# Reordering of the mixer's input projections, so that one pool block goes first and all value and gate blocks precede the convolutions, with slots, groups and the schedules of ScalarE, VectorE and TensorE rearranged to match

A Trainium2 kernel in raw Bass, reviewed for correctness before it was run.

## The reference

~~~python
import jax
import jax.numpy as jnp
from jax import lax
import numpy as np
D_MODEL = 1024
BATCH = 1
SEQ = 256
DEPTH = 2
DEC_BATCH = 8
DEC_SEQ = 8
PAST_LEN = 2048
PAGE_SIZE = 128
N_META = 16
MIX_WIDTH = D_MODEL
POOL_WIDTH = MIX_WIDTH // 2
CONV_WIDTH = MIX_WIDTH - POOL_WIDTH
POOL_WINDOWS = (2, 4, 8, 16)
N_POOL_GROUPS = len(POOL_WINDOWS)
POOL_GROUP = POOL_WIDTH // N_POOL_GROUPS
POOL_BUF = max(POOL_WINDOWS) - 1
CONV_KERNEL = 31
CONV_BUF = CONV_KERNEL - 1
IN_COLS = POOL_WIDTH + 2 * CONV_WIDTH
D_FF = ((8 * D_MODEL // 3 + 255) // 256) * 256
N_EXPERTS = 8
TOP_K = 2
EXPERT_FF = 7 * D_MODEL // 2
N_DENSE = (DEPTH + 1) // 2
N_MOE = DEPTH // 2
RMS_EPS = 1e-6
LN_EPS = 1e-5
kernel_name = 'hybrid_pool_conformer_conv_decoder_step'
def _rmsnorm(x, g):
    xf = x.astype(jnp.float32)
    y = xf * lax.rsqrt(jnp.mean(xf * xf, axis=-1, keepdims=True) + RMS_EPS)
    return (y * g.astype(jnp.float32)).astype(x.dtype)
def _layernorm(x, g, b):
    xf = x.astype(jnp.float32)
    mu = jnp.mean(xf, axis=-1, keepdims=True)
    var = jnp.mean(jnp.square(xf - mu), axis=-1, keepdims=True)
    y = (xf - mu) * lax.rsqrt(var + LN_EPS)
    return (y * g.astype(jnp.float32) + b.astype(jnp.float32)).astype(x.dtype)
def _pool_mixer(u_past, u_new, start_pos, w_grp, scale):
    n_past = u_past.shape[1]
    ext = jnp.concatenate([u_past.astype(u_new.dtype), u_new], axis=1)
    length = ext.shape[1]
    cs = jnp.cumsum(ext.astype(jnp.float32), axis=1)
    cs0 = jnp.pad(cs, ((0, 0), (1, 0), (0, 0)))
    rows = jnp.arange(n_past, length)
    pos = start_pos + rows
    pooled = []
    for g, win in enumerate(POOL_WINDOWS):
        ch = slice(g * POOL_GROUP, (g + 1) * POOL_GROUP)
        lo = jnp.maximum(rows + 1 - win, 0)
        s = cs0[:, rows + 1, ch] - cs0[:, lo, ch]
        cnt = jnp.minimum(pos + 1, win).astype(jnp.float32)
        pooled.append(s / cnt[None, :, None])
    pooled = jnp.concatenate(pooled, axis=-1) - u_new.astype(jnp.float32)
    b, t, _ = u_new.shape
    pg = pooled.astype(u_new.dtype).reshape(b, t, N_POOL_GROUPS, POOL_GROUP)
    out = jnp.einsum('btgc,gcd->btgd', pg, w_grp).reshape(b, t, POOL_WIDTH) * scale
    return out, ext[:, length - POOL_BUF:]
def _conv_module(a_past, z, dw_w, dw_b, ln_g, ln_b, pw_w):
    v = z[..., :CONV_WIDTH] * jax.nn.sigmoid(z[..., CONV_WIDTH:])
    ext = jnp.concatenate([a_past.astype(v.dtype), v], axis=1)
    y = lax.conv_general_dilated(
        ext, dw_w[:, None, :].astype(v.dtype), window_strides=(1,), padding='VALID',
        dimension_numbers=('NWC', 'WIO', 'NWC'), feature_group_count=CONV_WIDTH) + dw_b
    y = jax.nn.silu(_layernorm(y, ln_g, ln_b))
    return y @ pw_w, ext[:, ext.shape[1] - CONV_BUF:]
def _swiglu(x, wg, wu, wd):
    return (jax.nn.silu(x @ wg) * (x @ wu)) @ wd
def _moe(x, router_w, wg, wu, wd):
    b, t, d = x.shape
    xf = x.reshape(b * t, d)
    logits = (xf @ router_w).astype(jnp.float32)
    top_val, top_idx = lax.top_k(logits, TOP_K)
    gates = jax.nn.softmax(top_val, axis=-1)
    combine = jnp.sum(jax.nn.one_hot(top_idx, N_EXPERTS, dtype=jnp.float32) * gates[..., None], axis=1)
    y = jnp.zeros((b * t, d), jnp.float32)
    for e in range(N_EXPERTS):
        y = y + combine[:, e:e + 1] * _swiglu(xf, wg[e], wu[e], wd[e]).astype(jnp.float32)
    return y.astype(x.dtype).reshape(b, t, d)
def _trunk(h, pool_pasts, conv_pasts, pool_start, norm1_g, w_in, pool_w, pool_scale, conv_dw_w, conv_dw_b,
           conv_ln_g, conv_ln_b, conv_pw_w, w_out, norm2_g, ffn_w_gate, ffn_w_up, ffn_w_down,
           router_w, moe_w_gate, moe_w_up, moe_w_down):
    new_pool, new_conv = [], []
    for l in range(DEPTH):
        hn = _rmsnorm(h, norm1_g[l])
        u = hn @ w_in[l]
        pool_out, pool_buf = _pool_mixer(pool_pasts[l], u[..., :POOL_WIDTH], pool_start, pool_w[l], pool_scale[l])
        conv_out, conv_buf = _conv_module(conv_pasts[l], u[..., POOL_WIDTH:], conv_dw_w[l], conv_dw_b[l],
                                          conv_ln_g[l], conv_ln_b[l], conv_pw_w[l])
        h = h + jnp.concatenate([pool_out, conv_out], axis=-1) @ w_out[l]
        hn = _rmsnorm(h, norm2_g[l])
        if l % 2 == 0:
            i = l // 2
            h = h + _swiglu(hn, ffn_w_gate[i], ffn_w_up[i], ffn_w_down[i])
        else:
            i = l // 2
            h = h + _moe(hn, router_w[i], moe_w_gate[i], moe_w_up[i], moe_w_down[i])
        new_pool.append(pool_buf)
        new_conv.append(conv_buf)
    return h, jnp.stack(new_pool), jnp.stack(new_conv)
def setup_inputs(seed: int = 0) -> dict:
    key = jax.random.key(seed)
    ks = jax.random.split(key, 24)
    f32 = jnp.float32
    def nrm(k, shape, scale):
        return jax.random.normal(k, shape, f32) * scale
    return {
        'x_prompt': nrm(ks[0], (BATCH, SEQ, D_MODEL), 1.0),
        'x_sample': nrm(ks[1], (DEC_BATCH, DEC_SEQ, D_MODEL), 1.0),
        'state_pool': nrm(ks[2], (DEPTH, DEC_BATCH, POOL_BUF, POOL_WIDTH), 1.0),
        'state_conv': nrm(ks[3], (DEPTH, DEC_BATCH, CONV_BUF, CONV_WIDTH), 0.5),
        'meta_tokens': nrm(ks[4], (N_META, D_MODEL), 1.0),
        'norm1_g': 1.0 + nrm(ks[5], (DEPTH, D_MODEL), 0.02),
        'w_in': nrm(ks[6], (DEPTH, D_MODEL, IN_COLS), D_MODEL ** -0.5),
        'pool_w': nrm(ks[7], (DEPTH, N_POOL_GROUPS, POOL_GROUP, POOL_GROUP), POOL_GROUP ** -0.5),
        'pool_scale': 1.0 + nrm(ks[8], (DEPTH, POOL_WIDTH), 0.02),
        'conv_dw_w': nrm(ks[9], (DEPTH, CONV_KERNEL, CONV_WIDTH), CONV_KERNEL ** -0.5),
        'conv_dw_b': nrm(ks[10], (DEPTH, CONV_WIDTH), 0.02),
        'conv_ln_g': 1.0 + nrm(ks[11], (DEPTH, CONV_WIDTH), 0.02),
        'conv_ln_b': nrm(ks[12], (DEPTH, CONV_WIDTH), 0.02),
        'conv_pw_w': nrm(ks[13], (DEPTH, CONV_WIDTH, CONV_WIDTH), CONV_WIDTH ** -0.5),
        'w_out': nrm(ks[14], (DEPTH, MIX_WIDTH, D_MODEL), MIX_WIDTH ** -0.5),
        'norm2_g': 1.0 + nrm(ks[15], (DEPTH, D_MODEL), 0.02),
        'ffn_w_gate': nrm(ks[16], (N_DENSE, D_MODEL, D_FF), D_MODEL ** -0.5),
        'ffn_w_up': nrm(ks[17], (N_DENSE, D_MODEL, D_FF), D_MODEL ** -0.5),
        'ffn_w_down': nrm(ks[18], (N_DENSE, D_FF, D_MODEL), D_FF ** -0.5),
        'router_w': nrm(ks[19], (N_MOE, D_MODEL, N_EXPERTS), D_MODEL ** -0.5),
        'moe_w_gate': nrm(ks[20], (N_MOE, N_EXPERTS, D_MODEL, EXPERT_FF), D_MODEL ** -0.5),
        'moe_w_up': nrm(ks[21], (N_MOE, N_EXPERTS, D_MODEL, EXPERT_FF), D_MODEL ** -0.5),
        'moe_w_down': nrm(ks[22], (N_MOE, N_EXPERTS, EXPERT_FF, D_MODEL), EXPERT_FF ** -0.5),
        'final_norm_g': 1.0 + nrm(ks[23], (D_MODEL,), 0.02),
    }
def reference(x_prompt, x_sample, state_pool, state_conv, meta_tokens, norm1_g, w_in, pool_w, pool_scale,
              conv_dw_w, conv_dw_b, conv_ln_g, conv_ln_b, conv_pw_w, w_out, norm2_g, ffn_w_gate, ffn_w_up,
              ffn_w_down, router_w, moe_w_gate, moe_w_up, moe_w_down, final_norm_g):
    weights = (norm1_g, w_in, pool_w, pool_scale, conv_dw_w, conv_dw_b, conv_ln_g, conv_ln_b, conv_pw_w,
               w_out, norm2_g, ffn_w_gate, ffn_w_up, ffn_w_down, router_w, moe_w_gate, moe_w_up, moe_w_down)
    b = x_prompt.shape[0]
    meta = jnp.broadcast_to(meta_tokens[None].astype(x_prompt.dtype), (b, N_META, D_MODEL))
    hp = jnp.concatenate([meta, x_prompt], axis=1)
    zp = jnp.zeros((DEPTH, b, 0, POOL_WIDTH), x_prompt.dtype)
    zc = jnp.zeros((DEPTH, b, CONV_BUF, CONV_WIDTH), x_prompt.dtype)
    hp, new_pool_p, new_conv_p = _trunk(hp, zp, zc, 0, *weights)
    y_prompt = _rmsnorm(hp[:, N_META:], final_norm_g)
    hs, new_pool_s, new_conv_s = _trunk(x_sample, state_pool, state_conv, PAST_LEN - POOL_BUF, *weights)
    y_sample = _rmsnorm(hs, final_norm_g)
    return (y_prompt, y_sample, new_pool_p, new_conv_p, new_pool_s, new_conv_s)
_drawn_inputs = setup_inputs
def setup_inputs(seed=0):
    import zlib
    import numpy as np
    out = dict(_drawn_inputs(seed))
    spreads = {}
    factors = {}
    for name, (base, spread) in spreads.items():
        noise = np.random.default_rng([zlib.crc32(name.encode()), seed]).standard_normal(out[name].shape)
        drawn = base * np.exp(spread * noise) if base else spread * noise
        out[name] = jnp.asarray(drawn.astype(out[name].dtype))
    for name, factor in factors.items():
        out[name] = (out[name] * factor).astype(out[name].dtype)
    return out
~~~

## The kernel before

This version passed the check below.

Parts that the change does not touch are left out, as marked.

~~~python
from contextlib import ExitStack
import concourse.bass as bass
from concourse import mybir
F32 = mybir.dt.float32
F32R = mybir.dt.float32r
I32 = mybir.dt.int32
U32 = mybir.dt.uint32
ALU = mybir.AluOpType
ACT = mybir.ActivationFunctionType
AX = mybir.AxisListType
ds = bass.ds
P = 128
MM_BANKS = 6
RAW = 6
SPLIT = 3
SLOT = 2048
RSQRT_SEED = float(0x5F1FFFF9)
def hybrid_trunk(nc, x_prompt, x_sample, state_pool, state_conv, meta_tokens, norm1_g, w_in, pool_w,
                 pool_scale, conv_dw_w, conv_dw_b, conv_ln_g, conv_ln_b, conv_pw_w, w_out, norm2_g,
                 ffn_w_gate, ffn_w_up, ffn_w_down, router_w, moe_w_gate, moe_w_up, moe_w_down,
                 final_norm_g, y_prompt, y_sample, pool_p, conv_p, pool_s, conv_s):
    D = x_prompt.shape[2]
    SEQ, META = x_prompt.shape[1], meta_tokens.shape[0]
    DB, DS = x_sample.shape[0], x_sample.shape[1]
    L = w_in.shape[0]
    PW = state_pool.shape[3]
    CW = state_conv.shape[3]
    PB, CB = state_pool.shape[2], state_conv.shape[2]
    TAPS = conv_dw_w.shape[1]
    FF = ffn_w_gate.shape[2]
    NE = router_w.shape[2]
    EF = moe_w_gate.shape[3]
    KD = D // P
    TP = META + SEQ
    T = TP + DB * DS
    TT = T // 3
    KC = CW // P
    NG = PW // P
    NFT = FF // P
    WINDOWS = [2 << g for g in range(NG)]
    assert (L, KD, KC, NG, T % 3) == (2, 8, 4, 4, 0) and TT <= P
    PSEG, CSEG = PB + TP, CB + TP
    PS1, CS1 = PB + DS, CB + DS
    PEXT, CEXT = PSEG + DB * PS1, CSEG + DB * CS1
    HB = DB // 2
    WIN_ORDER = [2, 4, 3, 5, 1, 0]
    POOL_ORDER = (2, 3, 0, 1)
    PE_TILES, DVE_TILE = (0, 2, 3), 1
    Y_ORDER = (1, 0, 2, 3)
    DIAG_TAPS = SLOT // P
    VAR_AT = (6, 5)
    WARM = (12, 10)
    PE_TAPS = (TAPS, TAPS, TAPS - 1)
    DIAG_PARTS = [[(0, DIAG_TAPS), (DIAG_TAPS, n)] for n in PE_TAPS]
    N_DIAG = 2 * len(PE_TILES)
    W_AT, D_AT = (0, 1, 2, 5, 6, 11), (3, 4, 7, 8, 9, 10)
    S_POOL_W, S_PW, S_OUT = 12, 13, 14
    ACT_DIAG = (0, 1, 5)
    MIX_SLOTS = 12 + N_DIAG
    DOWN_PARTS = [[6, 6, 5, 5], [6, 6, 5, 5], [8, 8, 6], [8, 8, 6]]
    FFN_BASE = MIX_SLOTS
    N_GU = 2 * (FF // 256)
    DOWN_BASE = FFN_BASE + N_GU
    MIX_BASE = [0, DOWN_BASE + sum(len(x) for x in DOWN_PARTS)]
    MOE_BASE = MIX_BASE[1] + MIX_SLOTS
    NJ = EF // 512
    ES = 6 * NJ
    assert ES % RAW == 0
    CHUNKS = NE + 6
    def gate_slot(j):
# ... lines 71 to 73 left out
    def down_slot(j):
        return 6 * j + 8 if j < NJ - 1 else 6 * j + 4
    def turn_slot(j):
        return gate_slot(1) if j == 0 else down_slot(j - 1)
    HALF_DONE = (5, KD - 1)
    STATE_AFTER = 3
    GROUP = {}
    def plan(*names):
        for name in names:
            GROUP[name] = len(GROUP)
    plan(*[("x", k) for k in range(KD // 2)], ("params",), *[("x", k) for k in range(KD // 2, KD)])
    for l in range(L):
        plan(*[("win", l, 2 * s + i) for s in WIN_ORDER[:2] for i in (0, 1)])
        plan(("past_pool", l), ("past_conv", l, 0), ("past_conv", l, 1))
        plan(*[("win", l, 2 * WIN_ORDER[2] + i) for i in (0, 1)], ("conv", l, PE_TILES[0]))
        plan(*[("win", l, 2 * s + i) for s in WIN_ORDER[3:5] for i in (0, 1)])
        plan(*[("conv", l, c) for c in PE_TILES[1:]])
        plan(*[("win", l, g) for g in POOL_ORDER[2:]], *[("pool", l, g) for g in POOL_ORDER[:2]])
        plan(*[("pw", l, m) for m in range(KC)], *[("pool", l, g) for g in POOL_ORDER[2:]])
        for m in range(KD):
            plan(("wout", l, m))
            if l == 1 and m == STATE_AFTER:
                plan(*[("state", l, i) for i in range(5)])
            if l == 1 and m in HALF_DONE:
                plan(*[("htok", t, HALF_DONE.index(m)) for t in range(3)])
        if l == 0:
            plan(*[("state", l, i) for i in range(5)])
            plan(*[("gu", u, i) for u in range(FF // 256) for i in range(4)])
            plan(*[("down", m) for m in range(KD)])
    N_GROUPS = len(GROUP)
    xg = nc.dram_tensor("xg", (CHUNKS * P, D), F32, kind="Internal").ap()
    obuf = nc.dram_tensor("obuf", ((CHUNKS + 1) * P, D), F32, kind="Internal").ap()
    last_row = nc.dram_tensor("last_row", (T,), F32, kind="Internal").ap()
    xg_chunks = xg.rearrange("(c p) d -> c p d", p=P)
    obuf_chunks = obuf.rearrange("(c p) d -> c p d", p=P)
    with ExitStack() as ctx:
        def sem(name):
            return ctx.enter_context(nc.semaphore(name))
        def sb(name, shape, dt=F32, at=ctx):
            return at.enter_context(nc.sbuf_tensor(name, shape, dt))
# ... lines 114 to 123 left out
        state_io = sb("state_io", [DB * PB, 5, 512])
        params = sb("params", [P, 64 + L * KC * TAPS])
        rw = sb("rw", [P, KD, NE])
        rwg = sb("rwg", [P, KD, NE])
# ... lines 128 to 132 left out
        def tap(l, c, j):
            at = 64 + (l * KC + c) * TAPS + j
            return params[:, at:at + 1]
        dense = ExitStack()
        tap_hi = sb("tap_hi", [P, L * KC * TAPS], F32R, dense)
        tap_lo = sb("tap_lo", [P, L * KC * TAPS], F32, dense)
        x_hi = sb("x_hi", [P, KD, T], F32R, dense)
        x_lo = sb("x_lo", [P, KD, T], F32R, dense)
# ... lines 141 to 164 left out
        par_rows = sb("par_rows", [64, P], F32, first)
        dw_rows = sb("dw_rows", [TAPS, L, CW], F32, first)
        first.close()
        dense.close()
# ... lines 169 to 222 left out
        ps = ctx.enter_context(nc.psum_tensor("ps", [P, 8, 512], F32))
        SUM_BANK, TOKEN_SUMS = ps[:, 6, 0:T], ps[0:TT, 7, 0:3]
        TAP_BANK, N_TAPS = ps[:, 6, 0:L * KC * TAPS], L * KC * TAPS
        G_, U_, T_, X0, X1 = (ps[:, i, :] for i in (0, 1, 2, 5, 6))
        D_ = ps[:, 3:5, :]
        CONV_SUM = ps[:, 7, P:P + TP]
        LAST_BANKS = [ps[:, i, :] for i in (0, 1, 2, 5, 6, 7)]
# ... lines 230 to 236 left out
        sq_ready, sums_done, sums_read = sem("sq_ready"), sem("sums_done"), sem("sums_read")
        ext_zero = sem("ext_zero")
        z_scaled, tanh_done, v_done = sem("z_scaled"), sem("tanh_done"), sem("v_done")
        pooled, pooled_hi, pooled_lo = sem("pooled"), sem("pooled_hi"), sem("pooled_lo")
        m_hi_done = sem("m_hi_done")
        e_hi_done, e_lo_done, y_ready = sem("e_hi_done"), sem("e_lo_done"), sem("y_ready")
        tap_hi_done, tap_lo_done = sem("tap_hi_done"), sem("tap_lo_done")
        diag_hi_act, diag_hi_dve = sem("diag_hi_act"), sem("diag_hi_dve")
# ... lines 245 to 285 left out
        PIECES = token_pieces()
        SRC = {"meta": meta_tokens, "prompt": x_prompt[0], "sample": x_sample.rearrange("a b d -> (a b) d")}
        DST = {"prompt": y_prompt[0], "sample": y_sample.rearrange("a b d -> (a b) d")}
# ... lines 289 to 295 left out
        SUMS = {name: i for i, name in enumerate(
# ... lines 297 to 302 left out
        def dense_slots():
            out = []
            for l in range(L):
                mix = {at: blk(w_in[l], 0, KD, 256 * s, 256) for at, s in zip(W_AT, WIN_ORDER)}
                diag = [(("diag", l, c, a), z - a, P) for c, halves in zip(PE_TILES, DIAG_PARTS) for a, z in halves]
                mix.update(zip(D_AT, diag))
                out += [mix[at] for at in range(12)]
                out.append((pool_w[l].rearrange("g p n -> p g n"), NG, P))
# ... lines 311 to 322 left out
        SLOTS = dense_slots()
# ... lines 324 to 333 left out
        M_ORDER = (*POOL_ORDER[:2], *range(NG, KD), *POOL_ORDER[2:])
        DIAG = {MIX_BASE[l] + D_AT[k]: (l, k) for l in range(L) for k in range(N_DIAG)}
        def parts(n, size=SLOT):
            return raw[:, n % RAW, 0:size], w_hi[:, n % SPLIT, 0:size], w_lo[:, n % SPLIT, 0:size]
        def dense_used():
            out, n_w = [], 0
            for n in range(MOE_BASE):
# ... lines 341 to 351 left out
                else:
                    l, i = MIX_BASE.index(b), n - b
                    if i in D_AT and D_AT.index(i) % 2 == 0:
                        n_w += 1
                        out.append((w_used, n_w))
                        continue
                    last = (("win", l, 2 * WIN_ORDER[W_AT.index(i)] + 1) if i in W_AT else
                            ("conv", l, PE_TILES[D_AT.index(i) // 2]) if i in D_AT else
                            ("pool", l, POOL_ORDER[-1]) if i == S_POOL_W else
                            ("pw", l, KC - 1) if i == S_PW else ("wout", l, 2 * (i - S_OUT) + 1))
                    out.append((mm_done, GROUP[last] + 1))
            return out, n_w
        DENSE_USED, W_BASE = dense_used()
        PASS_USED = [None] * ES
# ... lines 366 to 369 left out
        W_PASS = PASS_USED.count(None)
        N_W = 0
# ... lines 372 to 383 left out
        def split_hi_dense(act, n):
            r, hi, lo = parts(n, slot_size(n))
            if is_diag(n):
                act.wait_ge(hi_done, n)
                act.sem_inc(hi_done, 1)
                l, k = DIAG[n]
                (_, _, c, a), taps, _ = SLOTS[n]
# ... lines 391 to 406 left out
        def split_lo_dense(dve, n):
            r, hi, lo = parts(n, slot_size(n))
            if is_diag(n):
                dve.wait_ge(lo_done, n)
                dve.sem_inc(lo_done, 1)
                l, k = DIAG[n]
                if k not in ACT_DIAG:
                    (_, _, c, a), taps, _ = SLOTS[n]
                    at = (l * KC + c) * TAPS + a
                    wait_used_dense(dve, n - SPLIT)
                    nc.vector.tensor_tensor(
# ... lines 418 to 435 left out
        def _(sp):
# ... lines 437 to 498 left out
            sp.wait_ge(o_stored, n_pass * 16 + 16)
            sp.sem_inc(o_early, 1)
            n_out = 0
            for t, r, m, name, row in PIECES:
# ... lines 503 to 509 left out
        def _(pool):
# ... lines 511 to 518 left out
            link(nc.gpsimd.memset(ones[:], 1.0))
            nc.gpsimd.sem_inc(consts, 1)
            link(nc.gpsimd.memset(before[:], 0.0))
            link(nc.gpsimd.affine_select(out=before[:], in_=before[:], compare_op=ALU.is_ge, fill=1.0,
# ... lines 523 to 529 left out
            def squares(i):
                if i > 1:
                    pool.wait_ge(sums_done, SUMS[("norm", i - 1)] + 1)
                for k in range(KD):
# ... lines 534 to 538 left out
                    link(nc.gpsimd.tensor_tensor(sqs, sqs, sq, ALU.add))
                pool.sem_inc(sq_ready, 1)
            def mixer_layer(l):
                if l == 0:
# ... lines 543 to 555 left out
                link(nc.gpsimd.memset(conv_ext[:, :, 0:CB], 0.0))
                pool.sem_inc(ext_zero, 1)
                for g in POOL_ORDER:
                    pool.wait_ge(evac, GROUP[("win", l, g)] + 1)
                    src, shift = pool_ext[:, g, :], 1
                    for s in range(g + 1):
# ... lines 562 to 565 left out
                        src, shift = dst, 2 * shift
                    mean, win = win_sum[:, (g + 1) % 2, :], WINDOWS[g]
                    link(nc.gpsimd.tensor_scalar(mean[:, PB:PEXT], src[:, PB:PEXT], 1.0 / win, 0.0,
                                                 ALU.mult, ALU.add))
                    link(nc.gpsimd.tensor_tensor(mean[:, PB:PB + win - 1], src[:, PB:PB + win - 1],
                                                 inv_cnt[:, 0:win - 1], ALU.mult))
                    link(nc.gpsimd.tensor_tensor(y_pool[:, g, 0:TP], mean[:, PB:PSEG], pool_ext[:, g, PB:PSEG],
                                                 ALU.subtract))
                    link(nc.gpsimd.tensor_tensor(samples(y_pool[:, g, TP:T])[:, :, 0:DS],
                                                 samples(mean[:, PSEG:PEXT])[:, :, PB:PS1],
                                                 samples(pool_ext[:, g, PSEG:PEXT])[:, :, PB:PS1], ALU.subtract))
                    pool.sem_inc(pooled, 1)
                pool.wait_ge(ln_lo, KC * (l + 1))
                for g in range(NG):
                    link(nc.gpsimd.tensor_copy(samples(z[:, g, 0:DB * PB]),
                                               samples(pool_ext[:, g, PSEG:PEXT])[:, :, DS:PS1]))
                    link(nc.gpsimd.tensor_copy(samples(y[:, g, 0:DB * CB]),
                                               samples(conv_ext[:, g, CSEG:CEXT])[:, :, DS:CS1]))
                pool.sem_inc(packed, 1)
                if l == 0:
                    squares(1)
# ... lines 587 to 600 left out
            link(nc.gpsimd.affine_select(out=earlier_e[:], in_=earlier_e[:], compare_op=ALU.is_ge, fill=0.0,
                                         base=-1, pattern=[[1, NE], [-1, NE]], channel_multiplier=0))
            pool.sem_inc(consts, 1)
            def fold(x, out):
                n = 2 * NE
# ... lines 606 to 617 left out
            pool.wait_ge(x_sent, 16 * 6)
            pool.sem_inc(x_rows, 1)
            pool.wait_ge(routed, 1)
            for c in (0, 1):
# ... lines 622 to 639 left out
            link(nc.gpsimd.tensor_copy(eids[:, 0:7], eids_f[:, 0:7]))
            pool.sem_inc(extra_done, 1)
            def gather_outputs(i, t, done):
                nc.gpsimd.indirect_dma_start(
# ... lines 644 to 668 left out
        FU = FF // 256
        LOOPS = FU // 3
# ... lines 671 to 683 left out
        def _(act):
# ... lines 685 to 697 left out
                                         ).then_inc(x_hi_done, 1)
            def mixer_layer(l):
                b = MIX_BASE[l]
                if l == 0:
                    split_to(b + W_AT[1])
                    for t, dump in enumerate((y, z, scratch)):
                        flat = dump[0:TT].rearrange("p k t -> p (k t)")[:, 0:D]
                        nc.scalar.activation(flat, x_tok[:, t, :], ACT.Square, accum_out=nt[0:TT, t, 3:4]
                                             ).then_inc(x_sq_done, 1)
                    act.dma_start(rw[:], router_w[0].rearrange("(k p) e -> p k e", p=P)).then_inc(rw_landed, 16)
                    act.wait_ge(taps_read, 1)
                    nc.scalar.activation(tap_hi[:], params[:, 64:], ACT.Copy).then_inc(tap_hi_done, 1)
                split_to(b + W_AT[2])
                split_to(b + D_AT[0])
                def past_rows():
                    act.wait_ge(evac, GROUP[("past_pool", l)])
                    act.wait_ge(mm_done, GROUP[("past_pool", l)] + 1)
                    nc.scalar.activation(
                        pool_ext[:, :, PSEG:PEXT].rearrange("p g (b t) -> p g b t", b=DB)[:, :, :, 0:PB],
                        ps[:, GROUP[("past_pool", l)] % MM_BANKS, 0:NG * DB * PB].rearrange(
                            "p (g b t) -> p g b t", g=NG, b=DB), ACT.Copy).then_inc(evac, 1)
                    for i in (0, 1):
                        act.wait_ge(mm_done, GROUP[("past_conv", l, i)] + 1)
                        nc.scalar.activation(
                            conv_ext[:, 2 * i:2 * i + 2, CSEG:CEXT].rearrange("p g (b t) -> p g b t", b=DB)[:, :, :, 0:CB],
                            ps[:, GROUP[("past_conv", l, i)] % MM_BANKS, 0:2 * DB * CB].rearrange(
                                "p (g b t) -> p g b t", g=2, b=DB), ACT.Copy).then_inc(evac, 1)
                def conv_with_bias(c):
                    act.wait_ge(evac, GROUP[("conv", l, c)])
                    act.wait_ge(mm_done, GROUP[("conv", l, c)] + 1)
                    nc.scalar.activation(y[:, c, 0:TP], ps[:, GROUP[("conv", l, c)] % MM_BANKS, 0:TP], ACT.Identity,
                                         bias=col(l, DWB, c)).then_inc(y_prompt_ready, 1)
                    act.wait_ge(y_prompt_ready, 2 * l + PE_TILES.index(c) + 1)
                    act.sem_inc(evac, 1)
                def gated(half):
                    for i in (0, 1):
                        c = 2 * half + i
                        act.wait_ge(z_scaled, KC * l + c + 1)
                        nc.scalar.activation(z[:, 2 + i, :], z[:, 2 + i, :], ACT.Tanh, scale=0.5
                                             ).then_inc(tanh_done, 1)
                    act.wait_ge(ext_zero, l + 1)
                    for q, c in enumerate(PE_TILES):
                        if c // 2 == half:
                            act.wait_ge(v_done, 8 * l + 2 * c + 1)
                            nc.scalar.activation(e_hi[:, q, :], conv_ext[:, c, 0:CSEG], ACT.Copy
                                                 ).then_inc(e_hi_done, 1)
                past_rows()
                gated(0)
                split_to(b + W_AT[4])
                conv_with_bias(PE_TILES[0])
                split_to(b + D_AT[2])
                gated(1)
                def pooled_high(g):
                    q = POOL_ORDER.index(g)
                    act.wait_ge(pooled, NG * l + q + 1)
                    nc.scalar.activation(pooled_at(g)[0], y_pool[:, g, :], ACT.Copy).then_inc(pooled_hi, 1)
                def m_high(name, k, scale):
                    act.wait_ge(mm_done, GROUP[name] + 1)
                    nc.scalar.activation(m_hi[:, k, :], ps[:, GROUP[name] % MM_BANKS, 0:T], ACT.Copy, scale=scale
                                         ).then_inc(m_hi_done, 1)
                split_to(b + D_AT[5])
                conv_with_bias(PE_TILES[1])
                pooled_high(POOL_ORDER[0])
                pooled_high(POOL_ORDER[1])
# ... lines 762 to 765 left out
                for c in range(KC):
# ... lines 767 to 771 left out
                    if c == 0:
                        act.wait_ge(mm_done, GROUP[("win", l, 2 * WIN_ORDER[-1] + 1)] + 1)
                    nc.scalar.activation(x_hi[:, c, :], z[:, c, :], ACT.Copy).then_inc(ln_act, 1)
                for g in POOL_ORDER[:2]:
# ... lines 776 to 889 left out
        def _(dve):
# ... lines 891 to 910 left out
            def rstd_from_sum(name, n, eps):
                dve.wait_ge(sums_done, SUMS[name] + 1)
                link(nc.vector.tensor_scalar(nrm_a, SUM_BANK, 1.0 / n, eps, ALU.mult, ALU.add))
                dve.sem_inc(sums_read, 1)
                rsqrt(nrm_a, rstd[:], nrm_t, sq)
            def rstd_by_token(name, n, eps):
                if name in SUMS:
                    dve.wait_ge(sums_done, SUMS[name] + 1)
                    link(nc.vector.tensor_scalar(nt[0:TT, :, 0], TOKEN_SUMS, 1.0 / n, eps, ALU.mult, ALU.add))
                    dve.sem_inc(sums_read, 1)
                else:
                    dve.wait_ge(x_sq_done, 3)
# ... lines 923 to 955 left out
            def mixer_layer(l):
                b = MIX_BASE[l]
                def conv_prompt(c, taps):
                    src, dst = conv_ext[:, c], y[:, c, 0:TP]
                    for j in taps:
                        if c == PE_TILES[-1]:
                            link(nc.vector.tensor_scalar(dst, src[:, j:j + TP], tap(l, c, j), col(l, DWB, c),
                                                         ALU.mult, ALU.add))
# ... lines 964 to 966 left out
                        else:
                            link(nc.vector.scalar_tensor_tensor(CONV_SUM if j < TAPS - 1 else dst, src[:, j:j + TP],
                                                                tap(l, c, j), CONV_SUM, ALU.mult, ALU.add))
                def conv_samples(c):
                    at = 64 + (l * KC + c) * TAPS
                    taps = params[:, at:at + TAPS].unsqueeze(1).unsqueeze(1).broadcast_to([P, HB, DS, TAPS])
                    prod_s = scratch[:].rearrange("p k t -> p (k t)")[:, T:T + HB * DS * TAPS].rearrange(
                        "p (b t j) -> p b t j", b=HB, t=DS)
                    for i in (0, 1):
                        past = samples(conv_ext[:, c, CSEG:CEXT])[:, HB * i:HB * (i + 1), :]
                        windows = bass.AP(past.tensor, past.offset, [*past.ap[0:2], [1, DS], [1, TAPS]])
                        link(nc.vector.tensor_tensor(prod_s, windows, taps, ALU.mult))
                        out = y[:, c, TP + HB * DS * i:TP + HB * DS * (i + 1)]
# ... lines 980 to 982 left out
                if l == 0:
                    dve.wait_ge(taps_turned, 1)
                    link(nc.vector.tensor_copy(params[:, 64:], TAP_BANK))
                    dve.sem_inc(taps_read, 1)
                    rstd_by_token(("norm", 0), D, 1e-6)
                split_to(b + 2)
                if l == 0:
                    dve.wait_ge(tap_hi_done, 1)
                    nc.vector.tensor_tensor(tap_lo[:], params[:, 64:], tap_hi[:].bitcast(F32), ALU.subtract
                                            ).then_inc(tap_lo_done, 1)
                else:
                    rstd_by_token(("norm", 2 * l), D, 1e-6)
                split_to(b + 3)
                dve.wait_ge(sums_done, SUMS[("spread norm", 2 * l)] + 1)
                link(nc.vector.tensor_copy(rstd[:], SUM_BANK))
                dve.sem_inc(sums_read, 1)
                def value(half):
                    for i in (0, 1):
                        g = ("win", l, 2 * WIN_ORDER[2 * half] + i)
                        made(g)
                        nc.vector.scalar_tensor_tensor(z[:, i, :], bank(g)[:, 0:T], 0.5, rstd[:], ALU.mult, ALU.mult
                                                       ).then_inc(evac, 1)
                def gate(half):
                    for i in (0, 1):
                        g = ("win", l, 2 * WIN_ORDER[2 * half + 1] + i)
                        made(g)
                        link(nc.vector.tensor_tensor(z[:, 2 + i, :], bank(g)[:, 0:T], rstd[:], ALU.mult))
                        dve.sem_inc(z_scaled, 1)
                        dve.sem_inc(evac, 1)
                def gated(half):
                    for i in (0, 1):
                        c = 2 * half + i
                        dve.wait_ge(tanh_done, KC * l + c + 1)
                        nc.vector.scalar_tensor_tensor(conv_ext[:, c, CB:CSEG], z[:, 2 + i, 0:TP], 1.0, z[:, i, 0:TP],
                                                       ALU.add, ALU.mult).then_inc(v_done, 1)
                        nc.vector.scalar_tensor_tensor(samples(conv_ext[:, c, CSEG:CEXT])[:, :, CB:CS1],
                                                       samples(z[:, 2 + i, TP:T]), 1.0, samples(z[:, i, TP:T]),
                                                       ALU.add, ALU.mult).then_inc(v_done, 1)
                    dve.wait_ge(v_done, 8 * l + 4 * (half + 1))
                    for q, c in enumerate(PE_TILES):
                        if c // 2 == half:
                            dve.wait_ge(e_hi_done, len(PE_TILES) * l + q + 1)
                            nc.vector.tensor_tensor(e_lo[:, q, :], conv_ext[:, c, 0:CSEG], e_hi[:, q, :].bitcast(F32),
                                                    ALU.subtract).then_inc(e_lo_done, 1)
                value(0)
                gate(0)
                dve.wait_ge(ext_zero, l + 1)
                gated(0)
                dve.wait_ge(evac, GROUP[("past_conv", l, 1)] + 1)
                split_to(b + D_AT[1])
                conv_samples(DVE_TILE)
                value(1)
                conv_samples(PE_TILES[0])
                split_to(b + W_AT[3])
                conv_prompt(DVE_TILE, range(0, 3))
                def pool_in(s, i):
                    g = 2 * WIN_ORDER[s] + i
                    made(("win", l, g))
                    link(nc.vector.tensor_tensor(pool_ext[:, g, PB:PSEG], bank(("win", l, g))[:, 0:TP],
                                                 rstd[:, 0:TP], ALU.mult))
                    nc.vector.tensor_tensor(samples(pool_ext[:, g, PSEG:PEXT])[:, :, PB:PS1],
                                            samples(bank(("win", l, g))[:, TP:T]), samples(rstd[:, TP:T]),
                                            ALU.mult).then_inc(evac, 1)
                split_to(b + W_AT[4])
                split_to(b + D_AT[2])
                conv_prompt(DVE_TILE, range(3, 6))
                dve.wait_ge(evac, GROUP[("conv", l, PE_TILES[0])] + 1)
                gate(1)
                split_to(b + D_AT[3])
                gated(1)
                conv_prompt(DVE_TILE, range(6, 9))
                for i in (0, 1):
                    pool_in(4, i)
                split_to(b + D_AT[4])
                conv_prompt(DVE_TILE, range(9, TAPS))
                dve.sem_inc(y_ready, 2)
                split_to(b + D_AT[5])
                def pooled_low(g):
                    hi, lo = pooled_at(g)
                    dve.wait_ge(pooled_hi, NG * l + POOL_ORDER.index(g) + 1)
                    nc.vector.tensor_tensor(lo, y_pool[:, g, :], hi.bitcast(F32), ALU.subtract).then_inc(pooled_lo, 1)
                def m_low(name, k, scale=None):
                    dve.wait_ge(m_hi_done, KD * l + M_ORDER.index(k) + 1)
                    src, hi = bank(name)[:, 0:T], m_hi[:, k, :].bitcast(F32)
                    ins = (nc.vector.tensor_tensor(m_lo[:, k, :], src, hi, ALU.subtract) if scale is None else
                           nc.vector.scalar_tensor_tensor(m_lo[:, k, :], src, scale, hi, ALU.mult, ALU.subtract))
                    ins.then_inc(evac, 1)
                conv_samples(PE_TILES[1])
                dve.sem_inc(y_ready, 1)
                conv_samples(PE_TILES[2])
                c = PE_TILES[2]
                conv_prompt(c, range(PE_TAPS[-1], TAPS))
                made(("conv", l, c))
                dve.wait_ge(evac, GROUP[("conv", l, c)])
                link(nc.vector.tensor_tensor(y[:, c, 0:TP], bank(("conv", l, c))[:, 0:TP], y[:, c, 0:TP], ALU.add))
                dve.sem_inc(evac, 1)
                dve.sem_inc(y_ready, 1)
                split_to(b + W_AT[5])
                dve.wait_ge(sums_done, SUMS[("mean", l)] + 1)
                for c in range(KC):
                    nc.vector.scalar_tensor_tensor(y[:, c, :], SUM_BANK, -1.0 / CW, y[:, c, :], ALU.mult, ALU.add
                                                   ).then_inc(ln_centred, 1)
                dve.wait_ge(ln_centred, KC * (l + 1))
                dve.sem_inc(sums_read, 1)
                split_to(b + S_PW)
                for g in POOL_ORDER[:2]:
                    pooled_low(g)
                rstd_by_token(("var", l), CW, 1e-5)
                pool_in(5, 0)
                dve.wait_ge(sums_done, SUMS[("spread var", l)] + 1)
                for c in range(KC):
                    nc.vector.tensor_tensor(y[:, c, :], y[:, c, :], SUM_BANK, ALU.mult).then_inc(ln_scaled, 1)
                pool_in(5, 1)
                for c in range(KC):
                    dve.wait_ge(ln_act, KC * l + c + 1)
                    nc.vector.tensor_tensor(x_lo[:, c, :], z[:, c, :], x_hi[:, c, :].bitcast(F32), ALU.subtract
                                            ).then_inc(ln_lo, 1)
                dve.sem_inc(sums_read, 1)
                for g in POOL_ORDER[:2]:
                    m_low(("pool", l, g), g, col(l, PSC, g))
# ... lines 1103 to 1141 left out
            def gate_up(i, uu, split):
# ... lines 1143 to 1147 left out
                dve.wait_ge(gate_scaled, u * 2 + 2)
                dve.sem_inc(evac, 2)
                split(2 * uu + 3)
                for x in (0, 1):
# ... lines 1152 to 1225 left out
            dve.wait_ge(route_step, 1)
            dve.sem_inc(d_done, 1)
            dve.sem_inc(o_stored, 16)
            for s in (e_silu, e_f, t_done, ft_lo_done):
                dve.sem_inc(s, 1)
            pick_expert(rank, ps[0:TT, 7, 0:3 * NE].rearrange("p (t e) -> p t e", t=3).unsqueeze(2)
                        .broadcast_to([TT, 3, 2, NE]))
# ... lines 1233 to 1244 left out
            nc.vector.tensor_copy(row_i[:], row[:]).then_inc(rows_done, 1)
            dve.sem_inc(routed, 1)
            dve.wait_ge(exp_done, 1)
            link(nc.vector.tensor_scalar(gt[:, :, 2], gt[:, :, 1], 1.0, None, ALU.add))
# ... lines 1249 to 1321 left out
        def _(pe):
# ... lines 1323 to 1401 left out
            def mixer_layer(l):
                b = MIX_BASE[l]
                def w_in_slot(s, halves=(0, 1), between=None):
                    n = b + W_AT[s]
                    split_ready(n)
                    for i in halves:
                        ready = (lambda k: pe.wait_ge(x_lo_done, KD * 2 * l + k + 1)) if s == 0 and i == 0 else None
                        project(("win", l, 2 * WIN_ORDER[s] + i), n, i, 256, ready, between)
                if l == 0:
                    outs = [group(("win", 0, 2 * WIN_ORDER[0] + i)) for i in (0, 1)]
                    hi, lo = dense_slot(0, 256)
                    for q in (0, 1):
# ... lines 1414 to 1426 left out
                    for o in range(L * KC):
                        ins = nc.tensor.transpose(TAP_BANK[:, TAPS * o:TAPS * (o + 1)],
                                                  dw_rows[:, o // KC, P * (o % KC):P * (o % KC + 1)],
                                                  ident[0:TAPS, 0:TAPS])
                    ins.then_inc(taps_turned, 1)
                else:
                    w_in_slot(0)
                    token_sums(("norm", 2 * l), sqs, sq_ready, 2 * l)
                w_in_slot(1)
                if l == 0:
                    pe.wait_ge(taps_read, 1)
                spread(("spread norm", 2 * l), 2 * l + 1)
                pe.wait_ge(past_landed, 16 * 3 * (l + 1))
                n_rows = DB * PB
                out = group(("past_pool", l))
                for g in range(NG):
                    ins = nc.tensor.transpose(out[:, n_rows * g:n_rows * (g + 1)], state_io[:, 0, P * g:P * (g + 1)],
                                              ident[0:n_rows, 0:n_rows])
                ins.then_inc(mm_done, 1)
                for i in (0, 1):
                    out = group(("past_conv", l, i))
                    for c in (0, 1):
                        for hb in (0, 1):
                            at = n_rows * (2 * c + hb)
                            ins = nc.tensor.transpose(out[:, at:at + n_rows],
                                                      state_io[:, 1 + hb, P * (2 * i + c):P * (2 * i + c + 1)],
                                                      ident[0:n_rows, 0:n_rows])
                    ins.then_inc(mm_done, 1)
                w_in_slot(2)
                def mean_of(c):
                    pe.wait_ge(y_ready, KC * l + Y_ORDER.index(c) + 1)
                    if c in PE_TILES[:2]:
                        pe.wait_ge(y_prompt_ready, 2 * l + PE_TILES.index(c) + 1)
                    return nc.tensor.matmul(SUM_BANK, ones[:], y[:, c, :], start=(c == Y_ORDER[0]), stop=(c == Y_ORDER[-1]))
                hi_taps = [sum(z - a for k, (a, z) in enumerate(sum(DIAG_PARTS, [])) if k in ACT_DIAG) * l]
                hi_slots = [(N_DIAG - len(ACT_DIAG)) * l]
                diag_taps = sum(PE_TAPS) * l
                for q, c in enumerate(PE_TILES):
                    if q == 1:
                        w_in_slot(3)
                        w_in_slot(4)
                    out = group(("conv", l, c))
                    pe.wait_ge(e_lo_done, len(PE_TILES) * l + q + 1)
                    for k, (first, end) in enumerate(DIAG_PARTS[q]):
                        n = b + D_AT[2 * q + k]
                        diag_taps += end - first
                        if 2 * q + k in ACT_DIAG:
                            hi_taps[0] += end - first
                            pe.wait_ge(diag_hi_act, hi_taps[0])
                        else:
                            hi_slots[0] += 1
                            pe.wait_ge(diag_hi_dve, hi_slots[0])
                        pe.wait_ge(diag_lo_done, diag_taps)
# ... lines 1480 to 1504 left out
                def spread_var(k):
                    if k == VAR_AT[1]:
                        spread(("spread var", l), 2 * l + 2)
                w_in_slot(5, (0,), square_sums)
                w_in_slot(5, (1,), spread_var)
                split_ready(b + S_POOL_W)
                for g in POOL_ORDER[:2]:
# ... lines 1512 to 1686 left out
_INS = ['x_prompt', 'x_sample', 'state_pool', 'state_conv', 'meta_tokens', 'norm1_g', 'w_in', 'pool_w', 'pool_scale',
        'conv_dw_w', 'conv_dw_b', 'conv_ln_g', 'conv_ln_b', 'conv_pw_w', 'w_out', 'norm2_g', 'ffn_w_gate', 'ffn_w_up',
        'ffn_w_down', 'router_w', 'moe_w_gate', 'moe_w_up', 'moe_w_down', 'final_norm_g']
def kernel(**inputs):
# ... lines 1691 to 1696 left out
    for name in _INS:
        a = _np.ascontiguousarray(inputs[name])
        arrays[f"in_{name}_dram"] = a
        args.append(nc.dram_tensor(f"in_{name}_dram", a.shape, _mybir.dt.from_np(a.dtype), kind="ExternalInput").ap())
# ... lines 1701 to 1705 left out
    for i, shape in enumerate(outs):
        args.append(nc.dram_tensor(f"out_{i}_dram", tuple(shape), _mybir.dt.float32, kind="ExternalOutput").ap())
# ... lines 1708 to 1711 left out
~~~

## The change

The mixer now projects pool groups 2 and 3 first, then all value and gate blocks, and only then runs the three TensorE convolutions back to back. This is meant to give GpSimd an early start on the long pooling windows and to keep TensorE busy while the gated convolution inputs are prepared. `WIN_ORDER`, `W_AT`, `D_AT` and the `GROUP` plan are changed together. The ScalarE and VectorE programs are reshuffled so that evacuations and weight splits follow the new order, with one diagonal high part moved from ScalarE to VectorE.

~~~diff
--- before.py
+++ after.py
@@ -42,9 +42,9 @@
     PSEG, CSEG = PB + TP, CB + TP
     PS1, CS1 = PB + DS, CB + DS
     PEXT, CEXT = PSEG + DB * PS1, CSEG + DB * CS1
     HB = DB // 2
-    WIN_ORDER = [2, 4, 3, 5, 1, 0]
+    WIN_ORDER = [1, 2, 4, 3, 5, 0]
     POOL_ORDER = (2, 3, 0, 1)
     PE_TILES, DVE_TILE = (0, 2, 3), 1
     Y_ORDER = (1, 0, 2, 3)
     DIAG_TAPS = SLOT // P
@@ -52,11 +52,11 @@
     WARM = (12, 10)
     PE_TAPS = (TAPS, TAPS, TAPS - 1)
     DIAG_PARTS = [[(0, DIAG_TAPS), (DIAG_TAPS, n)] for n in PE_TAPS]
     N_DIAG = 2 * len(PE_TILES)
-    W_AT, D_AT = (0, 1, 2, 5, 6, 11), (3, 4, 7, 8, 9, 10)
+    W_AT, D_AT = (0, 1, 2, 3, 4, 11), (5, 6, 7, 8, 9, 10)
     S_POOL_W, S_PW, S_OUT = 12, 13, 14
-    ACT_DIAG = (0, 1, 5)
+    ACT_DIAG = (0, 5)
     MIX_SLOTS = 12 + N_DIAG
     DOWN_PARTS = [[6, 6, 5, 5], [6, 6, 5, 5], [8, 8, 6], [8, 8, 6]]
     FFN_BASE = MIX_SLOTS
     N_GU = 2 * (FF // 256)
@@ -82,13 +82,12 @@
         for name in names:
             GROUP[name] = len(GROUP)
     plan(*[("x", k) for k in range(KD // 2)], ("params",), *[("x", k) for k in range(KD // 2, KD)])
     for l in range(L):
-        plan(*[("win", l, 2 * s + i) for s in WIN_ORDER[:2] for i in (0, 1)])
+        plan(*[("win", l, 2 * s + i) for s in WIN_ORDER[:3] for i in (0, 1)])
         plan(("past_pool", l), ("past_conv", l, 0), ("past_conv", l, 1))
-        plan(*[("win", l, 2 * WIN_ORDER[2] + i) for i in (0, 1)], ("conv", l, PE_TILES[0]))
         plan(*[("win", l, 2 * s + i) for s in WIN_ORDER[3:5] for i in (0, 1)])
-        plan(*[("conv", l, c) for c in PE_TILES[1:]])
+        plan(*[("conv", l, c) for c in PE_TILES])
         plan(*[("win", l, g) for g in POOL_ORDER[2:]], *[("pool", l, g) for g in POOL_ORDER[:2]])
         plan(*[("pw", l, m) for m in range(KC)], *[("pool", l, g) for g in POOL_ORDER[2:]])
         for m in range(KD):
             plan(("wout", l, m))
@@ -706,10 +705,9 @@
                                              ).then_inc(x_sq_done, 1)
                     act.dma_start(rw[:], router_w[0].rearrange("(k p) e -> p k e", p=P)).then_inc(rw_landed, 16)
                     act.wait_ge(taps_read, 1)
                     nc.scalar.activation(tap_hi[:], params[:, 64:], ACT.Copy).then_inc(tap_hi_done, 1)
-                split_to(b + W_AT[2])
-                split_to(b + D_AT[0])
+                split_to(b + W_AT[4])
                 def past_rows():
                     act.wait_ge(evac, GROUP[("past_pool", l)])
                     act.wait_ge(mm_done, GROUP[("past_pool", l)] + 1)
                     nc.scalar.activation(
@@ -742,12 +740,12 @@
                             nc.scalar.activation(e_hi[:, q, :], conv_ext[:, c, 0:CSEG], ACT.Copy
                                                  ).then_inc(e_hi_done, 1)
                 past_rows()
                 gated(0)
-                split_to(b + W_AT[4])
+                split_to(b + D_AT[1])
+                gated(1)
+                split_to(b + D_AT[2])
                 conv_with_bias(PE_TILES[0])
-                split_to(b + D_AT[2])
-                gated(1)
                 def pooled_high(g):
                     q = POOL_ORDER.index(g)
                     act.wait_ge(pooled, NG * l + q + 1)
                     nc.scalar.activation(pooled_at(g)[0], y_pool[:, g, :], ACT.Copy).then_inc(pooled_hi, 1)
@@ -997,15 +995,15 @@
                 link(nc.vector.tensor_copy(rstd[:], SUM_BANK))
                 dve.sem_inc(sums_read, 1)
                 def value(half):
                     for i in (0, 1):
-                        g = ("win", l, 2 * WIN_ORDER[2 * half] + i)
+                        g = ("win", l, 2 * WIN_ORDER[1 + 2 * half] + i)
                         made(g)
                         nc.vector.scalar_tensor_tensor(z[:, i, :], bank(g)[:, 0:T], 0.5, rstd[:], ALU.mult, ALU.mult
                                                        ).then_inc(evac, 1)
                 def gate(half):
                     for i in (0, 1):
-                        g = ("win", l, 2 * WIN_ORDER[2 * half + 1] + i)
+                        g = ("win", l, 2 * WIN_ORDER[2 + 2 * half] + i)
                         made(g)
                         link(nc.vector.tensor_tensor(z[:, 2 + i, :], bank(g)[:, 0:T], rstd[:], ALU.mult))
                         dve.sem_inc(z_scaled, 1)
                         dve.sem_inc(evac, 1)
@@ -1023,41 +1021,16 @@
                         if c // 2 == half:
                             dve.wait_ge(e_hi_done, len(PE_TILES) * l + q + 1)
                             nc.vector.tensor_tensor(e_lo[:, q, :], conv_ext[:, c, 0:CSEG], e_hi[:, q, :].bitcast(F32),
                                                     ALU.subtract).then_inc(e_lo_done, 1)
-                value(0)
-                gate(0)
-                dve.wait_ge(ext_zero, l + 1)
-                gated(0)
-                dve.wait_ge(evac, GROUP[("past_conv", l, 1)] + 1)
-                split_to(b + D_AT[1])
-                conv_samples(DVE_TILE)
-                value(1)
-                conv_samples(PE_TILES[0])
-                split_to(b + W_AT[3])
-                conv_prompt(DVE_TILE, range(0, 3))
                 def pool_in(s, i):
                     g = 2 * WIN_ORDER[s] + i
                     made(("win", l, g))
                     link(nc.vector.tensor_tensor(pool_ext[:, g, PB:PSEG], bank(("win", l, g))[:, 0:TP],
                                                  rstd[:, 0:TP], ALU.mult))
                     nc.vector.tensor_tensor(samples(pool_ext[:, g, PSEG:PEXT])[:, :, PB:PS1],
                                             samples(bank(("win", l, g))[:, TP:T]), samples(rstd[:, TP:T]),
                                             ALU.mult).then_inc(evac, 1)
-                split_to(b + W_AT[4])
-                split_to(b + D_AT[2])
-                conv_prompt(DVE_TILE, range(3, 6))
-                dve.wait_ge(evac, GROUP[("conv", l, PE_TILES[0])] + 1)
-                gate(1)
-                split_to(b + D_AT[3])
-                gated(1)
-                conv_prompt(DVE_TILE, range(6, 9))
-                for i in (0, 1):
-                    pool_in(4, i)
-                split_to(b + D_AT[4])
-                conv_prompt(DVE_TILE, range(9, TAPS))
-                dve.sem_inc(y_ready, 2)
-                split_to(b + D_AT[5])
                 def pooled_low(g):
                     hi, lo = pooled_at(g)
                     dve.wait_ge(pooled_hi, NG * l + POOL_ORDER.index(g) + 1)
                     nc.vector.tensor_tensor(lo, y_pool[:, g, :], hi.bitcast(F32), ALU.subtract).then_inc(pooled_lo, 1)
@@ -1066,10 +1039,31 @@
                     src, hi = bank(name)[:, 0:T], m_hi[:, k, :].bitcast(F32)
                     ins = (nc.vector.tensor_tensor(m_lo[:, k, :], src, hi, ALU.subtract) if scale is None else
                            nc.vector.scalar_tensor_tensor(m_lo[:, k, :], src, scale, hi, ALU.mult, ALU.subtract))
                     ins.then_inc(evac, 1)
+                for i in (0, 1):
+                    pool_in(0, i)
+                value(0)
+                split_to(b + W_AT[4])
+                gate(0)
+                dve.wait_ge(ext_zero, l + 1)
+                gated(0)
+                dve.wait_ge(evac, GROUP[("past_conv", l, 1)] + 1)
+                conv_samples(DVE_TILE)
+                value(1)
+                split_to(b + D_AT[1])
+                conv_samples(PE_TILES[0])
+                gate(1)
+                split_to(b + D_AT[2])
+                conv_prompt(DVE_TILE, range(0, 3))
+                gated(1)
+                conv_prompt(DVE_TILE, range(3, 7))
+                split_to(b + D_AT[3])
                 conv_samples(PE_TILES[1])
-                dve.sem_inc(y_ready, 1)
+                split_to(b + D_AT[4])
+                conv_prompt(DVE_TILE, range(7, TAPS))
+                dve.sem_inc(y_ready, 3)
+                split_to(b + D_AT[5])
                 conv_samples(PE_TILES[2])
                 c = PE_TILES[2]
                 conv_prompt(c, range(PE_TAPS[-1], TAPS))
                 made(("conv", l, c))
@@ -1435,8 +1429,9 @@
                 w_in_slot(1)
                 if l == 0:
                     pe.wait_ge(taps_read, 1)
                 spread(("spread norm", 2 * l), 2 * l + 1)
+                w_in_slot(2)
                 pe.wait_ge(past_landed, 16 * 3 * (l + 1))
                 n_rows = DB * PB
                 out = group(("past_pool", l))
                 for g in range(NG):
@@ -1451,9 +1446,10 @@
                             ins = nc.tensor.transpose(out[:, at:at + n_rows],
                                                       state_io[:, 1 + hb, P * (2 * i + c):P * (2 * i + c + 1)],
                                                       ident[0:n_rows, 0:n_rows])
                     ins.then_inc(mm_done, 1)
-                w_in_slot(2)
+                w_in_slot(3)
+                w_in_slot(4)
                 def mean_of(c):
                     pe.wait_ge(y_ready, KC * l + Y_ORDER.index(c) + 1)
                     if c in PE_TILES[:2]:
                         pe.wait_ge(y_prompt_ready, 2 * l + PE_TILES.index(c) + 1)
@@ -1461,11 +1457,8 @@
                 hi_taps = [sum(z - a for k, (a, z) in enumerate(sum(DIAG_PARTS, [])) if k in ACT_DIAG) * l]
                 hi_slots = [(N_DIAG - len(ACT_DIAG)) * l]
                 diag_taps = sum(PE_TAPS) * l
                 for q, c in enumerate(PE_TILES):
-                    if q == 1:
-                        w_in_slot(3)
-                        w_in_slot(4)
                     out = group(("conv", l, c))
                     pe.wait_ge(e_lo_done, len(PE_TILES) * l + q + 1)
                     for k, (first, end) in enumerate(DIAG_PARTS[q]):
                         n = b + D_AT[2 * q + k]
~~~

## The check

The check is the build for the chip, then a run in the instruction-level simulator with its race detector on. The run must end, and the outputs must be finite and agree with the reference within bounds. The ways it can end:

A. it passes
B. a data race: two accesses to the same memory (SBUF, PSUM or DRAM) that nothing orders, a PSUM bank conflict among them
C. a semaphore race: a wait that different increments can meet, or an increment or clear that is not ordered with a wait and can change what the wait sees
D. deadlock or hang: instructions wait on each other for ever, whether the build finds the cycle, the simulator stops, or the run times out
E. NaN or inf turns up in an output or on the way
F. wrong values: finite, but they differ from the reference by more than the check allows
G. a read of memory that was never written or still holds another tile's data, or an access out of bounds
H. the build refuses the kernel: no space, an operand or instruction that the hardware rules do not allow, or a check of the builder such as low-precision accumulation
I. the chip stops the program with an error

## The review, before the run

**Group numbers, layer 0.** The x and params groups take 0–8. The new plan gives:
- win 2, 3 = 9, 10 (pool)
- win 4, 5 = 11, 12 and win 8, 9 = 13, 14
- past_pool = 15, past_conv = 16, 17
- win 6, 7 = 18, 19 and win 10, 11 = 20, 21
- conv 0, 2, 3 = 22, 23, 24
- win 0, 1 = 25, 26

**Least trusted: `pool_ext` between ScalarE and GpSimd.** In the code shown, this buffer has three parties.
- VectorE's `pool_in` writes the new rows.
- ScalarE's `past_rows` writes the 15 past rows of each sample, at `[:, :, PSEG:PEXT]` with inner `0:PB`.
- GpSimd reads `src = pool_ext[:, g, :]` to build the window sums. It then uses `mean` for sample positions `PB:PS1`, so win 8 (g=2) needs 7 past rows and win 16 (g=3) needs all 15.

GpSimd's visible guard is `pool.wait_ge(evac, GROUP[("win", l, g)] + 1)`, which the diff does not touch. In the old plan win 2 came after past_pool, so the cumulative `evac` count also proved that the past rows were in place. Now g=2 waits for evac ≥ 10 and g=3 for evac ≥ 11.

The past rows are written only after `act.wait_ge(evac, GROUP[("past_pool", l)])`, which is evac ≥ 15, and after mm_done ≥ 16. ScalarE never waits for GpSimd there, so neither direction is ordered.

The timing is also against it. After evac reaches 10, VectorE still has the second `pool_in`, two `value`, a split and two `gate` instructions before 15. GpSimd can read in that gap. In layer 0 those bytes may be unwritten.

The omitted GpSimd lines could hide another wait, but the old order needed none. A memset of the whole buffer is unlikely, because `past_rows` does not wait on `ext_zero`. Groups 0 and 1 (evac ≥ 26, 27) remain safe.

**evac order.** Safe. VectorE counts 9–14, and ScalarE waits for 15 and counts 15–17. VectorE waits for 18 and counts 18–21. ScalarE waits for 22 and 23, and VectorE waits for 24. Dropping VectorE's wait on conv 0 is right, since gate(1) now precedes it.

**PSUM ring of six banks.** Assuming `group()` waits for the old bank's evacuation, past_pool needs evac ≥ 10, past_conv 11 and 12, gate(1) 15 and 16, and the convs 17–19. None waits on something behind itself.

**Split ring of three.**
- Slots 3 and 4 need slots 0 and 1, which are used before the past transposes.
- Slots 5 and 6 need W slots 2 and 3; slot 7 needs slot 4.
- Slots 8, 9 and 10 need diagonals 5, 6 and 7, which are used during conv 0 and the first half of conv 2.
- ScalarE and VectorE prepare slots 5 and 6 before either waits on conv 0. No cycle found.

**ScalarE and VectorE handshake.** `past_rows`, `gated(0)`, `gated(1)` and then `conv_with_bias` matches VectorE's gate(0), gated(0), value(1), gate(1), gated(1). `z` is rewritten only after gated(0) has consumed it.

**Diagonal counts.** `hi_taps` and `hi_slots` derive from `ACT_DIAG`, so (0, 5) gives four VectorE slots per layer on both sides. `dense_used` uses `D_AT.index(i) % 2`, which still marks the first halves.

**y_ready.** 3 + 1 = 4 per layer, as before. The +3 follows the samples of tiles 1, 0 and 2 and all of the DVE tile's prompt taps; ranges 0–3, 3–7 and 7–31 cover every tap once.

**Indices.** `value` uses `WIN_ORDER[1]` and `[3]` = 2, 3. `gate` uses `[2]` and `[4]` = 4, 5. `pool_in(0)` gives groups 2, 3 and `pool_in(5)` gives 0, 1. All are correct.

**Numerics and operands.** Arithmetic, shapes and dtypes are unchanged.

The missing order should surface as a data race. An unwritten read or a NaN might be reported sooner in layer 0, since GpSimd probably reads before the first write.

Chances: A 6%, B 64%, C 3%, D 4%, E 10%, F 3%, G 9%, H 1%, I 0%.

Forecast: B.

## The result

The version read memory that it had not written, or went out of bounds.

~~~text
RuntimeError: Attempt to read data for sbuf tensor pool_ext (id: 31) accessed memory that's partially uninitialized
~~~

## The repair

A later version passed the same check. Against the failing version:

~~~diff
--- before.py
+++ after.py
@@ -549,19 +549,19 @@
                 if l:
                     squares(2 * l)
                 else:
                     pool.wait_ge(evac, GROUP[("x", KD - 1)] + 1)
                     pool.wait_ge(taps_read, 1)
                 link(nc.gpsimd.memset(pool_ext[:, :, 0:PB], 0.0))
                 link(nc.gpsimd.memset(conv_ext[:, :, 0:CB], 0.0))
                 pool.sem_inc(ext_zero, 1)
                 for g in POOL_ORDER:
-                    pool.wait_ge(evac, GROUP[("win", l, g)] + 1)
+                    pool.wait_ge(evac, GROUP[("past_pool", l) if g in POOL_ORDER[:2] else ("win", l, g)] + 1)
                     src, shift = pool_ext[:, g, :], 1
                     for s in range(g + 1):
                         dst = win_sum[:, s % 2, :]
                         lo = 2 * shift - 1
                         link(nc.gpsimd.tensor_tensor(dst[:, lo:PEXT], src[:, lo:PEXT],
                                                      src[:, lo - shift:PEXT - shift], ALU.add))
                         src, shift = dst, 2 * shift
                     mean, win = win_sum[:, (g + 1) % 2, :], WINDOWS[g]
                     link(nc.gpsimd.tensor_scalar(mean[:, PB:PEXT], src[:, PB:PEXT], 1.0 / win, 0.0,
~~~

## Why

**The fault.** GpSimd builds the window sums of pool group g after this wait, which the change did not touch:

`pool.wait_ge(evac, GROUP[("win", l, g)] + 1)`

`evac` is one cumulative count over the evacuations of the groups in `GROUP`, and waits such as `act.wait_ge(evac, GROUP[("past_pool", l)])` keep its increments in group order. The wait therefore also proves that every group with a smaller number has been evacuated, and nothing about larger ones.

In layer 0 the x and params groups take 0–8. The old plan put win 4, 5, 8, 9 at 9–12, past_pool at 13, and win 2 and 3 at 21 and 22. GpSimd's waits were evac ≥ 22 and ≥ 23, so the past rows, counted at 14, were in place by implication.

`WIN_ORDER = [1, 2, 4, 3, 5, 0]` and the new `plan` lines put win 2 and 3 at 9 and 10 and past_pool at 15. The same wait now opens at evac ≥ 10 and ≥ 11.

**What GpSimd then reads.** PB is 15, TP is 272, DS is 8 and DB is 8, so PSEG = 287, PS1 = 23 and PEXT = 471. The first add takes `src[:, lo:PEXT]` and `src[:, lo - shift:PEXT - shift]` with `src = pool_ext[:, g, :]`, so it covers all 471 columns.

Of these, 15 are zeroed by `memset(pool_ext[:, :, 0:PB], 0.0)`. `pool_in` writes 272 prompt columns and 64 new sample columns. The other 120, the 15 past rows of each of eight samples, come, in the code shown, only from `past_rows` on ScalarE.

`past_rows` starts with `act.wait_ge(evac, GROUP[("past_pool", l)])`, which is evac ≥ 15. When GpSimd's wait opens at 10, VectorE still has `pool_in(0, 1)`, two `value`, a split and two `gate` instructions to do before 15. An add that starts then finds 351 columns written and 120 not, which fits "partially uninitialized" for `pool_ext`.

**The repair.** The one changed line waits for `GROUP[("past_pool", l) if g in POOL_ORDER[:2] else ("win", l, g)] + 1`. For groups 2 and 3 that is evac ≥ 16.

VectorE can bring the count only to 15, since its next increment, in `value(1)`, lies behind its wait for evac ≥ 18. The sixteenth increment is therefore the one on the first activation in `past_rows`, which writes `pool_ext`. It also lies above win 2 and 3, so the writes of both other engines to `pool_ext` are covered. Groups 0 and 1 keep evac ≥ 26 and ≥ 27.

This is a cure: it adds the missing order between writer and reader and initialises nothing merely to quiet the check. The repeated layer plan gives layer 1 the same order.

The slot positions, `ACT_DIAG`, the ScalarE and VectorE schedules and the `y_ready` count needed no repair. They are unchanged in the version that passed.

**Not settled.** The message names no instruction, group or layer. Group 2 in layer 0 is the first exposed read in GpSimd's code order, but group 3 had the same hole. Layer 1 was not reached if that reading is right. The same order was missing there (not run).

## On a chip

Yes. The Trainium skill's architecture page says the engines run in parallel and synchronise only through semaphores, and no semaphore here orders ScalarE's past rows before GpSimd's read. By the code, GpSimd could sum whatever SBUF held there and give wrong pooled values for the decode samples; no chip run is shown.

## The review in hindsight

The review named the cause exactly: the untouched wait in GpSimd, evac ≥ 10 against past rows written only after evac ≥ 15. It then chose B.

The step that went wrong is its ending: "The missing order should surface as a data race. An unwritten read or a NaN might be reported sooner in layer 0, since GpSimd probably reads before the first write." The second sentence argues for G or E, yet these got 9% and 10% and B 64%.

What it had already worked out points to the order of symptoms. Layer 0 is the first use of these columns, and it judged a memset of the whole buffer unlikely. It also found that the writer had to wait for five more `evac` increments after the reader was released. A read that comes first, of bytes nobody has written, can be refused at the read itself, before the conflicting write happens.

Its count of the past rows each window needs (7 and 15) is right for the values used. The first add, left out of the code before the review, runs over `lo:PEXT`, so every past row is read for both groups.

## What to carry to other kernels

A wait on a cumulative count whose increments come in number order also stands for every event with a smaller number. When events are renumbered, list for each untouched wait which buffers its reader uses and check that all their writers still count at or below the threshold, or are ordered by another wait. Do this above all where a buffer is filled by two engines and the wait names only one of them.

To forecast the symptom of a missing order, ask whether the bytes have ever been written: on first use, a reader that arrives early meets unwritten memory, and that is what the simulator reported here.
